# A change to a kernel

A Trainium2 kernel in raw Bass. Each change is traced through the code before it is run; then its result is given, and at the end why.

## The inputs

From the reference program:

~~~python
D_MODEL = 2048
BATCH = 1
SEQ = 512
DEPTH = 1
DEC_BATCH = 8
DEC_SEQ = 1
PAST_LEN = 1024
PAGE_SIZE = 128
MIX_WIDTH = D_MODEL
SSM_WIDTH = MIX_WIDTH // 2
ATTN_WIDTH = MIX_WIDTH - SSM_WIDTH
SSM_GROUP = 16
N_SSM_GROUPS = SSM_WIDTH // SSM_GROUP
SSM_STATE = 64
HEAD_DIM = 128
N_HEADS = ATTN_WIDTH // HEAD_DIM
D_IN = SSM_WIDTH + 3 * ATTN_WIDTH
DILATED_BRANCHES = ((128, 1), (512, 4), (2048, 16))
MAX_WINDOW = 2048
ROPE_THETA = 10000.0
N_EXPERT_GROUPS = 4
EXPERTS_PER_GROUP = 8
N_EXPERTS = N_EXPERT_GROUPS * EXPERTS_PER_GROUP
TOP_K = 2
EXPERT_FF = 512
MOE_BLOCK = 64
NORM_EPS = 1e-6
kernel_name = 'hymba_s5_dilated_hmoe_step'
F32 = jnp.float32
~~~

The reference program's inputs, by name, type and shape:

~~~text
x_prompt: float32 [1, 512, 2048]
x_sample: float32 [8, 1, 2048]
cache_k: float32 [1, 8, 1024, 8, 128]
cache_v: float32 [1, 8, 1024, 8, 128]
state_ssm_re: float32 [1, 8, 64, 64]
state_ssm_im: float32 [1, 8, 64, 64]
g_mix_norm: float32 [1, 2048]
w_in: float32 [1, 2048, 4096]
ssm_a_re: float32 [1, 64, 64]
ssm_a_im: float32 [1, 64, 64]
ssm_log_dt: float32 [1, 64]
ssm_b_re: float32 [1, 64, 64, 16]
ssm_b_im: float32 [1, 64, 64, 16]
ssm_c_re: float32 [1, 64, 16, 64]
ssm_c_im: float32 [1, 64, 16, 64]
ssm_d: float32 [1, 64, 16]
w_glu: float32 [1, 1024, 1024]
g_ssm_out: float32 [1, 1024]
g_attn_out: float32 [1, 1024]
w_out: float32 [1, 2048, 2048]
g_ffn_norm: float32 [1, 2048]
w_router_group: float32 [1, 2048, 4]
b_router_group: float32 [1, 4]
w_router_expert: float32 [1, 2048, 4, 8]
b_router_expert: float32 [1, 4, 8]
w_expert_gate: float32 [1, 32, 2048, 512]
w_expert_up: float32 [1, 32, 2048, 512]
w_expert_down: float32 [1, 32, 512, 2048]
g_final: float32 [2048]
~~~

## The kernel

This version passes the check below. Parts that the changes do not touch are left out, as marked.

~~~python
from contextlib import ExitStack
import concourse.bass as bass
from concourse import mybir
F32 = mybir.dt.float32
F16 = mybir.dt.float16
U32 = mybir.dt.uint32
ALU = mybir.AluOpType
ACT = mybir.ActivationFunctionType
X = mybir.AxisListType.X
P = 128
DM = 2048
KT_D = DM // P
SEQ, NS = 512, 8
T = SEQ + NS
# ... lines 15 to 20 left out
NE, EPG, NG, FF = 32, 8, 4, 512
CAP = 96
MAXB = -(-T // CAP)
NOV = (2 * T) // CAP
NBLK = NE + NOV
LISTG = 7
# ... lines 27 to 31 left out
BIG = 4096.0
def layout():
    at, off = {}, 0
    for name, n in (("ident", P), ("ones", P), ("rstd", T), ("cos", T), ("sin", T), ("gmix", 16), ("gso", 8),
                    ("gao", 8), ("gffn", 16), ("dskip", 8), ("lr", 64), ("li", 64), ("lamp", 64), ("coef", 64),
                    ("prod", 64), ("vsamp", 64), ("eps", 1), ("stat", 64), ("upper", P)):
        at[name] = off
# ... lines 39 to 45 stand in the diff
    return at
def build(nc, t):
    at = layout()
    ctx = ExitStack()
    with ctx:
        arena_t = ctx.enter_context(nc.sbuf_tensor("arena", [P, at["end"]], F32))
        psum_t = ctx.enter_context(nc.psum_tensor("psum", [P, 8 * 512], F32))
        arena = arena_t[:, :]
        ps = psum_t[:, :].rearrange("p (b n) -> p b n", b=8)
        def sem(name):
            return ctx.enter_context(nc.semaphore(name))
        def view(off, n):
            return arena[:, off:off + n]
        def region(name, n, shift=0):
            return view(at[name] + shift, n)
        def dram(name, shape):
            return nc.dram_tensor(name, shape, F32, kind="Internal").ap()
        h_rows = dram("h_rows", (T, DM))
        x2_rows = dram("x2_rows", (T, DM))
        y_rows = dram("y_rows", (2 * T, DM))
        ident, ones = region("ident", P), region("ones", P)
        rstd, cos, sin = region("rstd", T), region("cos", T), region("sin", T)
        gmix, gso, gao, gffn = region("gmix", 16), region("gso", 8), region("gao", 8), region("gffn", 16)
# ... lines 69 to 74 left out
        eps = region("eps", 1)
# ... lines 76 to 108 left out
        soff = at["A"] + 16384
        smp_key = view(soff, 128)
        smp_soft = view(soff + 128, 257)
        smp_mult = view(soff + 400, 257)
        smp_pt = view(soff + 660, 128)
        smp_diag = view(soff + 790, 64)
        smp_new = view(soff + 860, 64)
        glu_t = view(soff + 924, 2 * T).rearrange("p (s n) -> p s n", s=2)
        glu_q = view(soff + 1964, 2 * T).rearrange("p (s n) -> p s n", s=2)
        z2 = k
# ... lines 119 to 132 stand in the diff
              view(slots[4], 8192).rearrange("p (k n) -> p k n", k=16)]
        wd = view(slots[2], 8192).rearrange("p (k n) -> p k n", k=4)
        s_x = [sem(f"x_loaded{c}") for c in range(4)]
# ... lines 136 to 151 left out
        s_act = sem("act_chain")
# ... lines 153 to 175 left out
        s_stp, s_stpc, s_spv, s_so = sem("sample_probs_t"), sem("sample_probs_t_copied"), sem("sample_pv"), sem("sample_o")
# ... lines 177 to 180 left out
        s_zrt, s_ort = sem("z_root"), sem("o_root")
        s_mix = sem("mix_ready")
        s_x2l = sem("x_reloaded")
        s_op, s_x2 = sem("outproj_ready"), sem("x2_ready")
# ... lines 185 to 191 stand in the diff
        s_ml = sem("logits_zeroed")
        s_ra, s_rb = sem("router_act"), sem("router_dve")
# ... lines 194 to 201 stand in the diff
        s_z0 = sem("rows_zeroed")
        s_fin, s_fq, s_fr, s_fo = sem("final_loaded"), sem("final_sumsq"), sem("final_root"), sem("final_ready")
        s_fst = [sem(f"final_stored{j}") for j in range(2)]
# ... lines 205 to 210 stand in the diff
            def __call__(self, n):
# ... lines 212 to 229 stand in the diff
        rv16 = keep(5 * NBLK).bitcast(F16).rearrange("p (t b c) -> p t b c", t=5, c=2)
# ... lines 231 to 246 stand in the diff
        u3 = u[:, :, 0:SEQ].rearrange("p t (c j) -> p t c j", j=CHUNK)
        fx = [view(slots[0] + 6144 * b, DM) for b in range(2)]
        fy = [view(slots[0] + 6144 * b + DM, 2 * DM).rearrange("p (j n) -> p j n", j=2) for b in range(2)]
        fjunk, fg = view(slots[2], DM), view(slots[2] + DM, DM)
        fstat = stat[:, 0:10].rearrange("p (s n) -> p s n", s=2)
        TOKS = [P, P, P, P, NS]
# ... lines 253 to 258 left out
        def overflow_blocks(eng):
            eng.wait_ge(s_idx, NBLK // LISTG)
            return eng.value_load(ovexp_i[0:1, NOV:NOV + 1], min_val=0, max_val=NOV)
        def first(n):
            return type(n) is int and n == 0
        def blocks(eng, body):
# ... lines 265 to 269 left out
            more = overflow_blocks(eng)
# ... lines 271 to 277 left out
        def _(sp):
            for c in range(4):
                sp.dma_start(xg[:, 4 * c:4 * c + 4, :], t["x_cols"][:, 4 * c:4 * c + 4, :]).then_inc(s_x[c], 16)
                if c == 0:
                    sp.dma_start(view(0, 2 * P), t["c_mats"]).then_inc(s_const, 16)
                    sp.dma_start(region("gmix", 56), t["g_cols"]).then_inc(s_const, 16)
                    sp.dma_start(par, t["ssm_par"]).then_inc(s_par, 16)
            sp.dma_start(view(at["cos"], 2 * T), t["c_rope"]).then_inc(s_rc, 16)
            def load_w(n, src):
                sp.dma_start(wring[:, n % 2].rearrange("p k n -> p (k n)"), src).then_inc(s_w[n % 2], 16)
# ... lines 288 to 291 left out
            with sp.Fori(1, 16) as it:
                for j in range(2):
                    sp.wait_ge(s_proj, it * 2 + (j - 1))
                    sp.dma_start(wring[:, j].rearrange("p k n -> p (k n)"),
                                 t["w_in"][bass.ds(it * 2 + j, 1)].rearrange("o p n -> (o p) n")
                                 ).then_inc(s_w[j], 16)
            sp.wait_ge(s_rope, 16)
# ... lines 299 to 304 stand in the diff
            sp.dma_start(view(tail, 1024), t["c_branch"]).then_inc(s_attc, 16)
            sp.wait_ge(s_vout, 16)
            sp.wait_ge(s_vr, 8)
# ... lines 308 to 327 left out
            for b in range(4, NS):
                sp.wait_ge(s_skey, b - 3)
                sp.dma_start(kc[:, b % 4].rearrange("p h n -> p (h n)"), t["k_cache"][b]).then_inc(s_kc[b % 4], 16)
            for b in range(4, NS):
                sp.wait_ge(s_spv, b - 3)
# ... lines 333 to 348 stand in the diff
                sp.dma_start(wu[j], t["w_up"][bass.ds(e, 1)].rearrange("o (p k) n -> (o p) k n", k=16)
                             ).then_inc(s_e["u"][j], 16)
            def down(e):
# ... lines 352 to 389 stand in the diff
                if i >= 2:
                    sp.wait_ge(s_fo, i - 1)
                    sp.dma_start(t["y_out"][P * (i - 2):P * (i - 1), :], fx[b]).then_inc(s_fst[b], 16)
                    sp.wait_ge(s_fst[b], 16 * (i // 2))
                sp.dma_start(fx[b][0:n], x2_rows[P * i:P * i + n, :]).then_inc(s_finl[b], 16)
# ... lines 395 to 397 left out
            for i in (3, 4):
                n = TOKS[i]
# ... lines 400 to 406 left out
            sp.wait_ge(s_hst, 16 * 5)
        @block.tensor
        def _(pe):
            mm = pe.matmul
# ... lines 411 to 424 left out
            def proj(j, count, freed):
                pe.wait_ge(s_w[j], count)
                if freed is not None:
                    pe.wait_ge(*freed)
                product(j, lambda kk: wring[:, j, kk, :], lambda kk: xg[:, kk, :], 0, 16).then_inc(s_proj, 1)
# ... lines 430 to 541 left out
            for n in range(8):
# ... lines 543 to 546 left out
                product(n, lambda kk: gw[:, kk, :], lambda kk: u[:, kk, :], 0, 8).then_inc(s_glu, 1)
# ... lines 548 to 563 left out
            mm(ps[0:64, 7, 2 * P:2 * P + 1], prod, ones[:, 0:1], start=True, stop=True).then_inc(s_ssm, 1)
# ... lines 565 to 567 left out
            mm(ps[:, 6, P:P + 64], ones[0:64, :], smp_diag[0:64, :], start=True, stop=True).then_inc(s_stp, 1)
            pe.wait_ge(s_stpc, 1)
            for b in range(NS):
                pe.wait_ge(s_vc[b % 4], 16 * (b // 4 + 1))
                for h in range(NH):
                    for f in range(2):
                        c = 8 * b + h
                        last = mm(ps[:, 7, c:c + 1], vc[:, b % 4, f, P * h:P * (h + 1)],
                                  smp_pt[:, 64 * f + c:64 * f + c + 1], start=(f == 0), stop=(f == 1))
                last.then_inc(s_spv, 1)
            for n in range(8):
# ... lines 579 to 584 stand in the diff
                    pe.wait_ge(s_ort, 1)
                    pe.wait_ge(s_mix, 16)
                if n >= 2:
# ... lines 588 to 609 stand in the diff
                    last = mm(ps[:, 1, 32 * i:32 * (i + 1)], upper16 if ii == i else ones16, m16[:, ii, :],
# ... lines 611 to 631 stand in the diff
                    last.then_inc(s_xt, 1)
            def expert(n, j, it):
                pe.wait_ge(s_e["g"][j], it * 16 + 16)
                pe.wait_ge(s_xte, n * 4 + 4)
# ... lines 636 to 663 stand in the diff
            A = act.activation
            act.wait_ge(s_set, 1)
# ... lines 666 to 668 left out
            for c in range(4):
# ... lines 670 to 672 left out
                A(sq[:, c % 2], xg[:, 4 * c:4 * c + 4, :], ACT.Square).then_inc(s_sq, 1)
# ... lines 674 to 681 left out
            A(halves(rstd), ps[:, 4:6, 0:HALF], ACT.Sqrt, bias=eps, scale=1.0 / DM).then_inc(s_root, 1)
            act.wait_ge(s_ldve, 2)
            A(tmp[5], tmp[4], ACT.Sin).then_inc(s_lact, 1)
            A(tmp[6], tmp[4], ACT.Sin, scale=0.5).then_inc(s_lact, 1)
            act.wait_ge(s_bw, 1)
            for n in range(4):
                ri, c0, bank = n // 2, 4 * (n % 2), 4 * (1 - n % 2)
                act.wait_ge(s_inj, 4 * (n + 1))
                for r in range(4):
                    A(xs[:, ri, 4 * c0 + r:4 * c0 + r + 13:4, 1:NCH + 1],
                      ps[:, bank + r, :].rearrange("p (c n) -> p c n", c=4), ACT.Copy).then_inc(s_injev, 1)
            act.wait_ge(s_inj, 20)
            for r in range(4):
                A(xns[:, :, r:r + 29:4, :], ps[:, 4 + r, 0:16 * NS].rearrange("p (r c n) -> p r c n", r=2, c=8),
                  ACT.Copy).then_inc(s_injev, 1)
            for m in range(24):
# ... lines 698 to 706 left out
                A(halves(rope_in[:, m % 2, 0]), pair(m), ACT.Copy).then_inc(s_qev, 1)
            for n in range(8):
# ... lines 709 to 711 left out
                A(vrows[:, n // 2, 512 * (n % 2):512 * (n % 2 + 1)], ps[:, 4 + n % 4, :], ACT.Copy).then_inc(s_vrev, 1)
            def exps(a):
                act.wait_ge(s_mx, a + 1)
                w = P * (a % 4 + 1)
                A(sc[:, a % 2, 0:w], sc[:, a % 2, 0:w], ACT.Exp, bias=stat[:, a:a + 1], scale=SCALE).then_inc(s_exp, 1)
            def turned(a):
# ... lines 718 to 721 left out
                A(pt[:, qt, 0:qt + 1, :], ps[:, 4 + a % 2, 0:P * (qt + 1)].rearrange("p (j n) -> p j n", n=P),
                  ACT.Copy).then_inc(s_ptev, 1)
            def head_out(h):
                act.wait_ge(s_o, h + 1)
                A(q[:, h, 0:SEQ], ps[:, 6 + h % 2, :], ACT.Copy).then_inc(s_oev, 1)
# ... lines 727 to 740 left out
            for ct in range(8):
                act.wait_ge(s_y, ct + 1)
                A(u[:, ct, 0:SEQ], ps[:, 2 * (ct % 2), :], ACT.Gelu_apprx_tanh)
                A(u[:, ct, SEQ:T], ps[:, 2 * (ct % 2) + 1, 0:NS], ACT.Gelu_apprx_tanh).then_inc(s_z, 1)
            def squares(n, src, ready, count, freed, freed_at, done):
                act.wait_ge(ready, count)
                if freed_at > 0:
                    act.wait_ge(freed, freed_at)
                A(glu_q[:, n % 2], src[:, n, :], ACT.Square).then_inc(done, 1)
# ... lines 750 to 757 left out
            act.wait_ge(s_skey, NS)
            A(smp_key, ps[:, 6, 0:128], ACT.Copy).then_inc(s_skev, 1)
            act.wait_ge(s_smx, 1)
            A(smp_soft[0:64], smp_soft[0:64], ACT.Exp, bias=stat[0:64, 40:41], scale=SCALE).then_inc(s_sexp, 1)
            act.wait_ge(s_zss, 8)
            A(halves(rz), ps[:, 4:6, 0:HALF], ACT.Sqrt, bias=eps, scale=1.0 / (8 * P)).then_inc(s_zrt, 1)
            act.wait_ge(s_stp, 1)
            A(smp_pt, ps[:, 6, 0:128], ACT.Copy)
            A(smp_new, ps[:, 6, P:P + 64], ACT.Copy).then_inc(s_stpc, 1)
            for n in range(8):
# ... lines 768 to 804 stand in the diff
                A(fjunk[0:n], fx[i % 2][0:n], ACT.Square, accum_out=fstat[0:n, 0, i:i + 1]).then_inc(s_fq, 1)
                act.wait_ge(s_fq, i + 1)
                A(fstat[0:n, 0, i:i + 1], fstat[0:n, 0, i:i + 1], ACT.Sqrt, bias=eps[0:n], scale=1.0 / DM
                  ).then_inc(s_fr, 1)
        @block.gpsimd
        def _(pool):
            chain = [0]
            def link(ins):
                chain[0] += 1
                ins.then_inc(s_pool, 1)
                pool.wait_ge(s_pool, chain[0])
# ... lines 816 to 834 left out
            pool.wait_ge(s_rc, 16)
# ... lines 836 to 870 left out
            pool.wait_ge(s_cw, 1)
            pool.memset(stat[:, 63:64], 0.0).then_inc(s_lagc, 1)
# ... lines 873 to 896 stand in the diff
            tt, ts, stt = dve.tensor_tensor, dve.tensor_scalar, dve.scalar_tensor_tensor
            chain = [0]
            def link(ins):
                chain[0] += 1
                ins.then_inc(s_dve, 1)
                dve.wait_ge(s_dve, chain[0])
            dve.memset(eps, EPS).then_inc(s_set, 1)
# ... lines 904 to 912 left out
            ts(tmp[4], tmp[4], 3.1415925, -3.1415925, ALU.min, ALU.max).then_inc(s_ldve, 1)
# ... lines 914 to 918 left out
            dve.reciprocal(rstd, rstd).then_inc(s_rstd, 1)
# ... lines 920 to 935 left out
            for n in range(8):
                dve.wait_ge(s_proj, n + 1)
                tt(halves(u[:, n]), pair(n), halves(rstd), ALU.mult).then_inc(s_uev, 1)
                if n == 0:
# ... lines 940 to 958 left out
                    ts(lam_cross[:, 1], f, -1.0, None, ALU.mult).then_inc(s_ldve, 1)
# ... lines 960 to 965 left out
            with dve.Fori(0, NCH // 4) as it:
                for s in range(4):
                    done = it * 16 + (4 * s + 1)
                    dve.wait_ge(s_scan, done)
                    tt(scan_t[:, 0], column(it * 4 + s), lam_same, ALU.mult).then_inc(s_scan, 1)
                    tt(scan_t[:, 1, ::-1], column(it * 4 + s), lam_cross, ALU.mult).then_inc(s_scan, 1)
                    dve.wait_ge(s_scan, done + 1)
                    tt(scan_t[:, 2], scan_t[:, 0], column(it * 4 + (s + 1)), ALU.add).then_inc(s_scan, 1)
                    dve.wait_ge(s_scan, done + 3)
                    tt(column(it * 4 + (s + 1)), scan_t[:, 2], scan_t[:, 1], ALU.add).then_inc(s_scan, 1)
# ... lines 976 to 992 left out
            tt(prod.rearrange("p (b h) -> p b h", b=NS), sample(q), sample(k), ALU.mult).then_inc(s_samp, 1)
            dve.tensor_copy(vsamp.rearrange("p (b h) -> p b h", b=NS), sample(v)).then_inc(s_samp, 1)
            def mask(a):
# ... lines 996 to 1003 left out
                ts(stat[:, a:a + 1], stat[:, a:a + 1], -SCALE, None, ALU.mult).then_inc(s_mx, 1)
            def weights(a):
                w = P * (a % 4 + 1)
                dve.wait_ge(s_exp, a + 1)
                link(stt(sc[:, a % 2, 0:w], sc[:, a % 2, 0:w], 1.0, branch_n[:, 512 - w:512], ALU.mult, ALU.mult,
                         accum_out=stat[:, 32 + a % 2:33 + a % 2]))
                link(dve.reciprocal(stat[:, 34 + a % 2:35 + a % 2], stat[:, 32 + a % 2:33 + a % 2]))
                ts(sc[:, a % 2, 0:w], sc[:, a % 2, 0:w], stat[:, 34 + a % 2:35 + a % 2], None, ALU.mult).then_inc(s_p, 1)
# ... lines 1012 to 1017 left out
                weights(a)
            dve.wait_ge(s_lagc, 2)
# ... lines 1020 to 1025 stand in the diff
                tt(z2[:, n], u[:, n], glu_t[:, n % 2], ALU.mult).then_inc(s_z2, 1)
            soft, st = smp_soft[0:64], stat[0:64]
            dve.wait_ge(s_ssm, 1)
            link(dve.tensor_copy(soft, ps[0:64, 7, 0:257]))
            link(dve.tensor_reduce(st[:, 41:42], soft, X, ALU.max))
            ts(st[:, 40:41], st[:, 41:42], -SCALE, None, ALU.mult).then_inc(s_smx, 1)
            dve.wait_ge(s_attc, 32)
            dve.wait_ge(s_sexp, 1)
            link(stt(soft, soft, 1.0, smp_mult[0:64], ALU.mult, ALU.mult, accum_out=st[:, 42:43]))
            link(dve.reciprocal(st[:, 43:44], st[:, 42:43]))
            link(ts(soft, soft, st[:, 43:44], None, ALU.mult))
            ts(smp_diag[0:64], ident[0:64, 0:64], soft[:, 256:257], None, ALU.mult).then_inc(s_spr, 1)
            dve.wait_ge(s_zrt, 1)
            link(dve.reciprocal(rz, rz))
            for n in range(8):
                stt(z2[:, n], z2[:, n], gso[:, n:n + 1], rz, ALU.mult, ALU.mult).then_inc(s_mix, 1)
            dve.wait_ge(s_stpc, 1)
            dve.wait_ge(s_spv, NS)
            link(tt(smp_new, smp_new, vsamp, ALU.mult))
            link(tt(smp_new, ps[:, 7, 0:64], smp_new, ALU.add))
            dve.tensor_copy(sample(q), smp_new.rearrange("p (b h) -> p b h", b=NS)).then_inc(s_so, 1)
            dve.wait_ge(s_ort, 1)
            link(dve.reciprocal(ro, ro))
            for n in range(8):
                stt(q[:, n], q[:, n], gao[:, n:n + 1], ro, ALU.mult, ALU.mult).then_inc(s_mix, 1)
            dve.wait_ge(s_x2l, 16)
# ... lines 1052 to 1073 stand in the diff
                return ap.unsqueeze(1).to_broadcast([P, 5, n])
            def first_max(src, n, m, lower, index, hot):
                link(dve.tensor_reduce(m, src, X, ALU.max))
                link(tt(lower, src, full(m, n), ALU.is_lt))
                link(stt(lower, lower, 1000.0, every(iota_b[:, 0:n], n), ALU.mult, ALU.add))
                link(dve.tensor_reduce(index, lower, X, ALU.min))
                link(tt(hot, every(iota_b[:, 0:n], n), full(index, n), ALU.is_equal))
            gmax, gidx, gsum, gate1, m1, ex, e1, m2, e2 = S5c[0], S5c[1], S5c[2], S5c[3], S5c[4], S5c[5], S5c[6], S5c[7], S5c[8]
            lg = logit[:, :, 0:NG]
# ... lines 1083 to 1123 left out
            for j, (hot, e) in enumerate(((L32[2], e1), (L32[5], e2))):
# ... lines 1125 to 1138 left out
                link(ts(w_, w_, 1.0, None, ALU.add))
                link(tt(w_, w_, valid, ALU.mult))
                link(ts(S5c[16], tok, 2.0, float(1 + j), ALU.mult, ALU.add))
                link(tt(B42[0], every(iota_b, NBLK), full(o_, NBLK), ALU.is_equal))
                link(tt(B42[1], B42[0], full(w_, NBLK), ALU.mult))
                link(tt(posblk, posblk, B42[1], ALU.add))
                link(tt(B42[1], B42[0], full(S5c[16], NBLK), ALU.mult))
                link(tt(B42[2], B42[2], B42[1], ALU.add))
# ... lines 1147 to 1188 stand in the diff
                b = i % 2
                dve.wait_ge(s_finl[b], 32 * (i // 2 + 1))
                for j in range(2):
                    ins = stt(fx[b][0:n], fy[b][0:n, j, :], gate_w[0:n, i, j:j + 1], fx[b][0:n], ALU.mult, ALU.add)
# ... lines 1193 to 1196 left out
                link(dve.reciprocal(fstat[0:n, 1, i:i + 1], fstat[0:n, 0, i:i + 1]))
                stt(fx[b][0:n], fx[b][0:n], fstat[0:n, 1, i:i + 1], fg[0:n], ALU.mult, ALU.mult).then_inc(s_fo, 1)
# ... lines 1199 to 1205 left out
def constants():
# ... lines 1207 to 1224 left out
    c["c_router"] = np.concatenate([np.tile(np.arange(NBLK), (P, 1)), np.tile(np.arange(1, CAP + 1), (P, 1)),
                                    tok < T, np.minimum(tok, T)], 1).astype(np.float32)
    return c
def host_inputs(a):
# ... lines 1229 to 1263 left out
    rows = key_positions(a["cache_k"].shape[2])[0]
# ... lines 1265 to 1267 left out
    wr = np.concatenate([a["w_router_group"][0], a["w_router_expert"][0].reshape(DM, NE)], 1)
# ... lines 1269 to 1295 left out
~~~

## The check

Each version is built for the chip and then run in the instruction-level simulator with its race detector on. The run must end, and the outputs must be finite and agree with the reference within bounds. A version can fail by a data race, a semaphore race, a deadlock, NaN or inf, wrong values, a read of memory that it has not written, or a refusal by the build. The simulator fills memory that was never written with NaN and refuses most reads of bytes that still belong to an earlier tile.

## Change 1, to the kernel above

~~~diff
--- before.py
+++ after.py
@@ -39,7 +39,7 @@
         off += n
     off = 2600
     for name, n in (("A", 16 * T), ("R", 11664), ("W", 4096), ("U", 8 * T), ("Q", 8 * T), ("K", 8 * T),
-                    ("V", 8 * T), ("X", 9280)):
+                    ("V", 8 * T), ("X", 9792)):
         at[name] = off
         off += n
     at["end"] = off
@@ -119,14 +119,16 @@
         rz, ro = view(soff + 3004, T), region("rstd", T)
         x2 = xg
         ms = at["R"]
-        x2row, hrow, grep = view(ms, DM), view(ms + DM, DM), view(ms + 2 * DM, DM)
+        x2row = view(ms, 4 * DM).rearrange("p (i n) -> p i n", i=4)
+        x2_of = [x2row[:, i, :] for i in range(4)] + [region("V", DM, 512)]
+        rowjunk = region("V", 512)
         ro_at = at["cos"]
-        xrow = view(ms, DM)
-        xtr = view(ms + DM, 3072).rearrange("p (s k n) -> p s k n", s=2, k=16)
-        sil = view(ms + 5120, 384)
-        actt = view(ms + 5504, 384).rearrange("p (m n) -> p m n", m=4)
-        yrow = view(ms + 5888, DM)
-        slots = [at["R"] + 8912 + 8192 * j for j in range(4)] + [at["A"]]
+        xrow = [view(ms + DM * j, DM) for j in range(2)]
+        xtr = view(ms + 4096, 1536).rearrange("p (k n) -> p k n", k=16)
+        sil = view(ms + 5632, 384)
+        actt = view(ms + 6016, 384).rearrange("p (m n) -> p m n", m=4)
+        yrow = view(ms + 6400, DM)
+        slots = [at["R"] + 9424 + 8192 * j for j in range(4)] + [at["A"]]
         wg = [view(slots[0], 8192).rearrange("p (k n) -> p k n", k=16),
               view(slots[3], 8192).rearrange("p (k n) -> p k n", k=16)]
         wu = [view(slots[1], 8192).rearrange("p (k n) -> p k n", k=16),
@@ -185,7 +187,7 @@
         s_rc = sem("router_const_loaded")
         s_gwr = sem("router_weights_ready")
         s_tr, s_trev = sem("x2_transposed"), sem("x2_rows_ready")
-        s_rss, s_rrs = sem("row_sumsq"), sem("row_rstd")
+        s_rss, s_rrt, s_rrs = sem("row_sumsq"), sem("row_root"), sem("row_rstd")
         s_hr = sem("h_row_ready")
         s_x2st, s_hst = sem("x2_stored"), sem("h_stored")
         s_lg = sem("logits_psum")
@@ -194,8 +196,8 @@
         s_pos, s_posc = sem("positions_psum"), sem("positions_copied")
         s_sel, s_lst, s_idx = sem("selection_ready"), sem("lists_psum"), sem("indices_ready")
         s_e = {n: [sem(f"{n}_loaded{j}") for j in range(c)] for n, c in (("g", 2), ("u", 2), ("d", 1))}
-        s_ic = sem("index_column_ready")
-        s_gat, s_sct = sem("rows_gathered"), sem("rows_scattered")
+        s_ig, s_is = sem("gather_index_ready"), sem("scatter_index_ready")
+        s_gat, s_sct = [sem(f"rows_gathered{j}") for j in range(2)], sem("rows_scattered")
         s_xt, s_xte = sem("x_transposed"), sem("x_t_ready")
         s_ga, s_up, s_si, s_ac = sem("gate_psum"), sem("up_psum"), sem("silu_ready"), sem("act_ready")
         s_dn, s_yv = sem("down_psum"), sem("y_ready_rows")
@@ -205,6 +207,7 @@
         s_finl = [sem(f"final_loaded{j}") for j in range(2)]
         s_held = sem("pool_waited")
         s_gf = sem("g_final_loaded")
+        s_gt = sem("g_ffn_table_loaded")
         class Cols:
             def __init__(self, base):
                 self.at = base
@@ -212,18 +215,20 @@
                 self.at += n
                 return view(self.at - n, n)
         col = Cols(ro_at)
+        row_part = col(20).rearrange("p (i g) -> p i g", g=4)
         row_sum, row_rstd = col(5), col(5)
         wr = col(576).rearrange("p (k n) -> p k n", k=16)
         rbias = col(36)
         iota_b, iota_s, valid, tok = col(NBLK), col(CAP), col(5), col(5)
-        router_const = view(ro_at + 622, NBLK + CAP + 10)
+        router_const = view(ro_at + 642, NBLK + CAP + 10)
         logit = col(180).rearrange("p (t n) -> p t n", t=5)
-        keep = Cols(ms + 5888 + DM)
+        keep = Cols(ms + 6400 + DM)
         gate_w = keep(10).rearrange("p (t j) -> p t j", t=5)
-        idx_g = keep(NBLK + 1).bitcast(U32)
+        idx_g = keep(NBLK + 2).bitcast(U32)
         idx_s = keep(NBLK + 1).bitcast(U32)
         idx_now = keep(4).bitcast(U32)
-        novt = keep(1)
+        none = keep(2 * LISTG)
+        gtab = keep(16)
         ovexp = keep(NOV)
         ovexp_i = keep(NOV + 1).bitcast(U32)
         posblk = keep(5 * NBLK).rearrange("p (t b) -> p t b", t=5)
@@ -231,16 +236,16 @@
         upper16 = keep(64).bitcast(F16)
         ones16 = keep(64).bitcast(F16)
         m16 = keep(80).bitcast(F16).rearrange("p (t e) -> p t e", t=5)
-        assert keep.at <= ms + 8912 + 1, keep.at - ms
-        sel16 = view(ms + 5888, 1680).bitcast(F16).rearrange("p (t b s) -> p t b s", t=5, b=LISTG)
-        rt = Cols(ms)
+        assert keep.at <= ms + 9424, keep.at - ms
+        rt = Cols(at["A"])
+        sel16 = [c.bitcast(F16).rearrange("p (t b s) -> p t b s", t=5, b=LISTG) for c in (yrow[:, 0:1680], rt(1680))]
         L32 = [rt(160).rearrange("p (t e) -> p t e", t=5) for _ in range(8)]
         B42 = [rt(5 * NBLK).rearrange("p (t b) -> p t b", t=5) for _ in range(5)]
         S5c = [rt(5) for _ in range(24)]
         E32 = [rt(32) for _ in range(8)]
         G20 = [rt(20).rearrange("p (t g) -> p t g", t=5) for _ in range(4)]
         ovt, ovt2 = (rt(NOV * NE).rearrange("p (o e) -> p o e", o=NOV) for _ in range(2))
-        assert rt.at <= ms + 3 * DM
+        assert rt.at <= at["R"]
         assert col.at <= at["gmix"]
         glu_w = region("W", 4096).rearrange("p (s n) -> p s n", s=4)
         y3 = [ps[:, 2 * b, :].rearrange("p (c j) -> p c j", j=CHUNK) for b in range(2)]
@@ -299,6 +304,10 @@
             sp.dma_start(t["k_out"], k).then_inc(s_kout, 16)
             sp.wait_ge(s_rope, 24)
             sp.dma_start(t["v_out"], v).then_inc(s_vout, 16)
+            sp.dma_start(view(ro_at + 30, 576), t["w_router"]).then_inc(s_rc, 16)
+            sp.dma_start(rbias, t["b_router"].to_broadcast([P, 36])).then_inc(s_rc, 16)
+            sp.dma_start(router_const, t["c_router"]).then_inc(s_rc, 16)
+            sp.dma_start(region("upper", P), t["c_upper"]).then_inc(s_rc, 16)
             sp.wait_ge(s_proj, 32)
             sp.wait_ge(s_state, 1)
             sp.dma_start(cw[:, 0], t["ssm_c"]).then_inc(s_c, 16)
@@ -333,16 +342,19 @@
                 sp.dma_start(vc[:, b % 4].rearrange("p f n -> p (f n)"), t["v_cache"][b]).then_inc(s_vc[b % 4], 16)
             sp.wait_ge(s_spv, NS)
             sp.dma_start(x2, t["x_cols"]).then_inc(s_x2l, 16)
+            def store_x2(g):
+                c = slice(512 * g, 512 * (g + 1))
+                sp.wait_ge(s_trev, 5 * (g + 1))
+                sp.dma_start(x2_rows[0:SEQ, c].rearrange("(i p) n -> p i n", p=P), x2row[:, 0:4, c]
+                             ).then_inc(s_x2st, 16)
+                sp.dma_start(x2_rows[SEQ:T, c], x2_of[4][0:NS, c]).then_inc(s_x2st, 16)
             for n in range(2, 16):
+                if n % 4 == 3 and n > 4:
+                    store_x2(n // 4 - 1)
                 sp.wait_ge(s_op, n - 1)
                 load_w(n, t["w_out"][n])
-            sp.wait_ge(s_mix, 16)
-            sp.dma_start(view(ro_at + 10, 576), t["w_router"]).then_inc(s_rc, 16)
-            sp.dma_start(rbias, t["b_router"].to_broadcast([P, 36])).then_inc(s_rc, 16)
-            sp.dma_start(router_const, t["c_router"]).then_inc(s_rc, 16)
-            sp.dma_start(grep, t["g_ffn"].to_broadcast([P, DM])).then_inc(s_rc, 16)
-            sp.dma_start(region("upper", P), t["c_upper"]).then_inc(s_rc, 16)
-            def gate_up(e, j):
+            store_x2(3)
+            def gate(e, j):
                 sp.dma_start(wg[j], t["w_gate"][bass.ds(e, 1)].rearrange("o (p k) n -> (o p) k n", k=16)
                              ).then_inc(s_e["g"][j], 16)
             def up(e, j):
@@ -352,38 +364,45 @@
                 sp.dma_start(wd, t["w_down"][bass.ds(e, 1)].rearrange("o (k p) n -> p (o k) n", k=4)
                              ).then_inc(s_e["d"][0], 16)
             sp.wait_ge(s_op, 16)
-            gate_up(0, 0)
+            gate(0, 0)
+            for i, n in enumerate(TOKS):
+                sp.wait_ge(s_hr, i + 1)
+                sp.dma_start(h_rows[P * i:P * i + n, :], x2_of[i][0:n]).then_inc(s_hst, 16)
+            sp.dma_start(gtab, t["g_ffn"].rearrange("o (p k) -> (o p) k", k=16)).then_inc(s_gt, 16)
+            sp.wait_ge(s_hst, 16 * 5)
             up(0, 0)
             down(0)
-            gate_up(1, 1)
-            for i, n in enumerate(TOKS):
-                sp.wait_ge(s_trev, 4 * (i + 1))
-                sp.dma_start(x2_rows[P * i:P * i + n, :], x2row[0:n, :]).then_inc(s_x2st, 16)
-                sp.wait_ge(s_hr, i + 1)
-                sp.dma_start(h_rows[P * i:P * i + n, :], hrow[0:n, :]).then_inc(s_hst, 16)
-            sp.wait_ge(s_lg, 5)
+            for j in range(2):
+                sp.wait_ge(s_gat[j], 16)
+            gate(1, 1)
+            sp.wait_ge(s_lst, NBLK // LISTG)
             up(1, 1)
-            sp.wait_ge(s_dn, 1)
-            down(1)
-            def loads(e, j, it):
-                sp.wait_ge(s_ga, it * 2 + (j - 1))
-                gate_up(e, j)
-                sp.wait_ge(s_up, it * 2 + (j - 1))
-                up(e, j)
-                sp.wait_ge(s_dn, it * 2 + j)
-                down(e)
-            with sp.Fori(1, NE // 2) as it:
+            def loads(m, j):
+                sp.wait_ge(s_ga, m + 1)
+                gate(m + 2, j)
+                sp.wait_ge(s_up, m + 1)
+                up(m + 2, j)
+                sp.wait_ge(s_dn, m * 4 + 4)
+                down(m + 1)
+            with sp.Fori(0, NE // 2 - 1) as it:
                 for j in range(2):
-                    loads(it * 2 + j, j, it)
+                    loads(it * 2 + j, j)
+            sp.wait_ge(s_dn, 4 * (NE - 1))
+            down(NE - 1)
             more = overflow_blocks(sp)
             with sp.Fori(NE // 2, NBLK // 2) as it:
                 for j in range(2):
                     with sp.If(it * 2 + (j - NE) < more):
                         e = sp.value_load(ovexp_i[0:1, bass.ds(it * 2 + (j - NE), 1)], min_val=0, max_val=NE - 1)
-                        loads(e, j, it)
-            sp.wait_ge(s_dn, more + NE)
+                        sp.wait_ge(s_ga, it * 2 + (j - 1))
+                        gate(e, j)
+                        sp.wait_ge(s_up, it * 2 + (j - 1))
+                        up(e, j)
+                        sp.wait_ge(s_dn, it * 8 + 4 * j)
+                        down(e)
+            sp.wait_ge(s_dn, more * 4 + 4 * NE)
             sp.wait_ge(s_sct, more * 16 + 16 * NE)
-            sp.wait_ge(s_x2st, 16 * 5)
+            sp.wait_ge(s_x2st, 16 * 8)
             sp.dma_start(fg, t["g_final"].to_broadcast([P, DM])).then_inc(s_gf, 16)
             for i, n in enumerate(TOKS):
                 b = i % 2
@@ -579,6 +598,26 @@
                 if n == 0:
                     pe.wait_ge(s_sig, 8)
                 sum_sq(n, s_osq, s_oss, 0)
+            def rows_of_x2(g):
+                pe.wait_ge(s_x2, 4 * g + 4)
+                if g == 0:
+                    pe.wait_ge(s_zrt, 1)
+                    pe.wait_ge(s_so, 1)
+                    pe.wait_ge(s_gwr, 1)
+                for i, n in enumerate(TOKS):
+                    b = 5 * g + i
+                    if b >= 3:
+                        pe.wait_ge(s_trev, b - 2)
+                    for m in range(4):
+                        last = pe.transpose(ps[0:n, 4 + b % 3, P * m:P * (m + 1)],
+                                            x2[:, 4 * g + m, P * i:P * i + n], ident)
+                    last.then_inc(s_tr, 1)
+                for i, n in enumerate(TOKS):
+                    for kk in range(4 * g, 4 * g + 4):
+                        last = mm(ps[0:n, 7, 36 * i:36 * (i + 1)], x2[:, kk, P * i:P * i + n], wr[:, kk, :],
+                                  start=(kk == 0 and i == 0), stop=(kk == 15), skip_group_check=True)
+                if g == 3:
+                    last.then_inc(s_lg, 1)
             for n in range(16):
                 pe.wait_ge(s_w[n % 2], 16 * (20 + n // 2 + 1))
                 if n == 0:
@@ -588,22 +627,9 @@
                     pe.wait_ge(s_x2, n - 1)
                 product(n, lambda kk: wring[:, n % 2, kk, :],
                         lambda kk: z2[:, kk, :] if kk < 8 else q[:, kk - 8, :], 0, 16).then_inc(s_op, 1)
-            pe.wait_ge(s_x2, 16)
-            pe.wait_ge(s_zrt, 1)
-            pe.wait_ge(s_so, 1)
-            pe.wait_ge(s_gwr, 1)
-            for i, n in enumerate(TOKS):
-                for g in range(4):
-                    if i:
-                        pe.wait_ge(s_trev, 4 * (i - 1) + g + 1)
-                    for m in range(4):
-                        last = pe.transpose(ps[0:n, 4 + g, P * m:P * (m + 1)],
-                                            x2[:, 4 * g + m, P * i:P * i + n], ident)
-                    last.then_inc(s_tr, 1)
-                for kk in range(16):
-                    last = mm(ps[0:n, 0, 36 * i:36 * (i + 1)], x2[:, kk, P * i:P * i + n], wr[:, kk, :],
-                              start=(kk == 0), stop=(kk == 15))
-                last.then_inc(s_lg, 1)
+                if n % 4 == 0 and n:
+                    rows_of_x2(n // 4 - 1)
+            rows_of_x2(3)
             pe.wait_ge(s_rb, 1)
             for i in range(6):
                 for ii in range(min(i, 4) + 1):
@@ -611,21 +637,21 @@
                               start=(ii == 0), stop=(ii == min(i, 4)))
             last.then_inc(s_pos, 1)
             pe.wait_ge(s_trev, 20)
-            for g in range(NBLK // LISTG):
+            def lists(g):
                 pe.wait_ge(s_sel, g + 1)
                 if g >= 2:
                     pe.wait_ge(s_idx, g - 1)
                 for b in range(LISTG):
                     for i in range(5):
-                        last = mm(ps[0:CAP, 4 + g % 2, 2 * b:2 * b + 2], sel16[:, i, b, :],
+                        last = mm(ps[0:CAP, 4 + g % 2, 2 * b:2 * b + 2], sel16[g % 2][:, i, b, :],
                                   rv16[:, i, LISTG * g + b, :], start=(i == 0), stop=(i == 4))
                 last.then_inc(s_lst, 1)
-            def turn_rows(n, j, count):
-                pe.wait_ge(s_gat, n * 16 + 16)
-                rows = xrow[0:CAP, :].rearrange("p (m k) -> p k m", k=16)
+            def turn_rows(n, j, it):
+                pe.wait_ge(s_gat[j], it * 16 + 16)
+                rows = xrow[j][0:CAP, :].rearrange("p (m k) -> p k m", k=16)
                 for g in range(4):
-                    if count is not None or g >= 2:
-                        pe.wait_ge(s_xte, (0 if count is None else count) + (g - 1))
+                    if not first(n) or g >= 2:
+                        pe.wait_ge(s_xte, n * 4 + (g - 1))
                     for m in range(5 * g, min(5 * g + 5, 16)):
                         last = pe.transpose(ps[:, g % 2, CAP * (m - 5 * g):CAP * (m - 5 * g + 1)], rows[:, m, :],
                                             ident[0:CAP, 0:CAP])
@@ -636,28 +662,32 @@
                 for m in range(4):
                     for kk in range(16):
                         last = mm(ps[:, 2, CAP * m:CAP * (m + 1)], wg[j][:, kk, P * m:P * (m + 1)],
-                                  xtr[:, j, kk, :], start=(kk == 0), stop=(kk == 15))
+                                  xtr[:, kk, :], start=(kk == 0), stop=(kk == 15))
                 last.then_inc(s_ga, 1)
+                if first(n):
+                    for g in range(3, NBLK // LISTG):
+                        lists(g)
                 pe.wait_ge(s_e["u"][j], it * 16 + 16)
                 for m in range(4):
                     for kk in range(16):
                         last = mm(ps[:, 3, CAP * m:CAP * (m + 1)], wu[j][:, kk, P * m:P * (m + 1)],
-                                  xtr[:, j, kk, :], start=(kk == 0), stop=(kk == 15))
+                                  xtr[:, kk, :], start=(kk == 0), stop=(kk == 15))
                 last.then_inc(s_up, 1)
-                turn_rows(n + 1, 1 - j, n * 4 + 4)
+                turn_rows(n + 1, 1 - j, it + j)
                 pe.wait_ge(s_e["d"][0], n * 16 + 16)
                 pe.wait_ge(s_ac, n + 1)
-                if not first(n):
+                if first(n):
+                    pe.wait_ge(s_idx, NBLK // LISTG)
+                else:
                     pe.wait_ge(s_yv, n * 4)
                 for c in range(4):
                     for kk in range(4):
                         last = mm(ps[0:CAP, 4 + c, :], actt[:, kk, :], wd[:, kk, 512 * c:512 * (c + 1)],
                                   start=(kk == 0), stop=(kk == 3))
-                    if c == 3:
-                        last.then_inc(s_dn, 1)
-                    last = None
-            pe.wait_ge(s_idx, NBLK // LISTG)
-            turn_rows(0, 0, None)
+                    last.then_inc(s_dn, 1)
+            for g in range(3):
+                lists(g)
+            turn_rows(0, 0, 0)
             blocks(pe, expert)
         @block.scalar
         def _(act):
@@ -768,37 +798,36 @@
                 squares(n, q, s_so, 1, s_oss, n - 1, s_osq)
             act.wait_ge(s_oss, 8)
             A(halves(ro), ps[:, 0:2, 0:HALF], ACT.Sqrt, bias=eps, scale=1.0 / (8 * P)).then_inc(s_ort, 1)
-            act.wait_ge(s_op, 16)
+            for b in range(20):
+                g, i = b // 5, b % 5
+                n = TOKS[i]
+                part = x2_of[i][0:n, 512 * g:512 * (g + 1)]
+                act.wait_ge(s_tr, b + 1)
+                A(part, ps[0:n, 4 + b % 3, :], ACT.Copy).then_inc(s_trev, 1)
+                act.wait_ge(s_trev, b + 1)
+                if b:
+                    act.wait_ge(s_rss, b)
+                A(rowjunk[0:n], part, ACT.Square, accum_out=row_part[0:n, i, g:g + 1]).then_inc(s_rss, 1)
+            act.wait_ge(s_rrs, 1)
+            A(row_sum, row_sum, ACT.Sqrt, bias=eps, scale=1.0 / DM).then_inc(s_rrt, 1)
+            act.wait_ge(s_rrs, 2)
+            act.wait_ge(s_x2st, 16 * 8)
             for i, n in enumerate(TOKS):
-                if i:
-                    act.wait_ge(s_hr, i)
-                    act.wait_ge(s_x2st, 16 * i)
-                    act.wait_ge(s_hst, 16 * i)
-                for g in range(4):
-                    act.wait_ge(s_tr, 4 * i + g + 1)
-                    A(x2row[0:n, 512 * g:512 * (g + 1)], ps[0:n, 4 + g, :], ACT.Copy).then_inc(s_trev, 1)
-                act.wait_ge(s_trev, 4 * i + 4)
-                A(hrow[0:n, :], x2row[0:n, :], ACT.Square, accum_out=row_sum[0:n, i:i + 1]).then_inc(s_act, 1)
-                act.wait_ge(s_act, i + 1)
-                A(row_sum[0:n, i:i + 1], row_sum[0:n, i:i + 1], ACT.Sqrt, bias=eps[0:n], scale=1.0 / DM
-                  ).then_inc(s_rss, 1)
+                A(x2_of[i][0:n], x2_of[i][0:n], ACT.Copy, scale=row_rstd[0:n, i:i + 1]).then_inc(s_hr, 1)
             act.wait_ge(s_ra, 1)
             A(G20[2], G20[2], ACT.Exp).then_inc(s_ra, 1)
             act.wait_ge(s_ra, 3)
             A(S5c[5], S5c[5], ACT.Exp).then_inc(s_ra, 1)
-            def rows_turned(n, j):
-                for g in range(4):
-                    act.wait_ge(s_xt, n * 4 + (g + 1))
-                    w = min(5, 16 - 5 * g)
-                    A(xtr[:, j, 5 * g:5 * g + w, :], ps[:, g % 2, 0:CAP * w].rearrange("p (k n) -> p k n", n=CAP),
-                      ACT.Copy).then_inc(s_xte, 1)
             def expert(n, j, it):
                 act.wait_ge(s_ga, n + 1)
                 if not first(n):
                     act.wait_ge(s_ac, n)
                 A(sil, ps[:, 2, 0:4 * CAP], ACT.Silu).then_inc(s_si, 1)
-                rows_turned(n + 1, 1 - j)
-            rows_turned(0, 0)
+                if not first(n):
+                    act.wait_ge(s_sct, n * 16)
+                for c in range(4):
+                    act.wait_ge(s_dn, n * 4 + (c + 1))
+                    A(yrow[0:CAP, 512 * c:512 * (c + 1)], ps[0:CAP, 4 + c, :], ACT.Copy).then_inc(s_yv, 1)
             more = blocks(act, expert)
             for i, n in enumerate(TOKS):
                 act.wait_ge(s_fin, i + 1)
@@ -873,24 +902,28 @@
             def held():
                 pool.sem_inc(s_held, 1)
             def gather(n, j):
-                pool.wait_ge(s_ic, n + 1)
+                pool.wait_ge(s_ig, n + 1)
                 held()
                 pool.indirect_dma_start(
-                    out=xrow[0:CAP, :], out_offset=None, in_=h_rows,
+                    out=xrow[j][0:CAP, :], out_offset=None, in_=h_rows,
                     in_offset=bass.IndirectOffsetOnAxis(ap=idx_now[0:CAP, j:j + 1], axis=0),
-                    bounds_check=T - 1, oob_is_err=False).then_inc(s_gat, 16)
+                    bounds_check=T - 1, oob_is_err=False).then_inc(s_gat[j], 16)
             def expert(n, j, it):
                 pool.wait_ge(s_xt, n * 4 + 4)
-                gather(n + 1, 1 - j)
+                gather(n + 2, j)
+                pool.wait_ge(s_is, n + 1)
                 pool.wait_ge(s_yv, n * 4 + 4)
                 held()
                 pool.indirect_dma_start(
                     out=y_rows, out_offset=bass.IndirectOffsetOnAxis(ap=idx_now[0:CAP, 2 + j:3 + j], axis=0),
                     in_=yrow[0:CAP, :], in_offset=None,
                     bounds_check=2 * T - 1, oob_is_err=False).then_inc(s_sct, 16)
-            pool.wait_ge(s_z0, 1)
             pool.wait_ge(s_hst, 16 * 5)
-            gather(0, 0)
+            for j in range(2):
+                pool.memset(xrow[j], 0.0).then_inc(s_z0, 1)
+            pool.wait_ge(s_z0, 2)
+            for j in range(2):
+                gather(j, j)
             blocks(pool, expert)
         @block.vector
         def _(dve):
@@ -1020,6 +1053,9 @@
             for ct in range(8):
                 last = stt(lagk[:, ct, 0, :], ident, dskip[:, ct:ct + 1], lagk[:, ct, 0, :], ALU.mult, ALU.add)
             last.then_inc(s_lagd, 1)
+            dve.wait_ge(s_rc, 16 * 5)
+            dve.memset(row_part, 0.0)
+            tt(wr, wr, gffn.unsqueeze(2).to_broadcast([P, 16, 36]), ALU.mult).then_inc(s_gwr, 1)
             dve.wait_ge(s_kout, 16)
             for n in range(8):
                 dve.wait_ge(s_sig, n + 1)
@@ -1052,22 +1088,19 @@
             for n in range(16):
                 dve.wait_ge(s_op, n + 1)
                 tt(halves(x2[:, n]), pair(n), halves(x2[:, n]), ALU.add).then_inc(s_x2, 1)
-            dve.wait_ge(s_rc, 16 * 6)
-            tt(wr, wr, gffn.unsqueeze(2).to_broadcast([P, 16, 36]), ALU.mult).then_inc(s_gwr, 1)
+            dve.wait_ge(s_rss, 20)
+            dve.tensor_reduce(row_sum, row_part, X, ALU.add).then_inc(s_rrs, 1)
+            link(dve.memset(logit, 0.0))
+            dve.wait_ge(s_rrt, 1)
+            dve.reciprocal(row_rstd, row_sum).then_inc(s_rrs, 1)
+            dve.wait_ge(s_rrs, 2)
+            dve.wait_ge(s_lg, 1)
             for i, n in enumerate(TOKS):
-                dve.wait_ge(s_rss, i + 1)
-                link(dve.reciprocal(row_rstd[0:n, i:i + 1], row_sum[0:n, i:i + 1]))
-                stt(hrow[0:n], x2row[0:n], row_rstd[0:n, i:i + 1], grep[0:n], ALU.mult, ALU.mult).then_inc(s_hr, 1)
-            link(dve.memset(logit, 0.0))
-            dve.wait_ge(s_lg, 5)
-            for i, n in enumerate(TOKS):
-                last = stt(logit[0:n, i, :], ps[0:n, 0, 36 * i:36 * (i + 1)], row_rstd[0:n, i:i + 1], rbias[0:n],
+                last = stt(logit[0:n, i, :], ps[0:n, 7, 36 * i:36 * (i + 1)], row_rstd[0:n, i:i + 1], rbias[0:n],
                            ALU.mult, ALU.add)
             link(last)
             dve.tensor_copy(upper16, region("upper", P))
             dve.memset(ones16, 1.0)
-            dve.wait_ge(s_x2st, 16 * 5)
-            dve.wait_ge(s_hst, 16 * 5)
             def full(ap, n):
                 return ap.unsqueeze(2).to_broadcast([P, 5, n])
             def every(ap, n):
@@ -1147,42 +1180,53 @@
             link(ts(S5c[17], tok, 1.0, None, ALU.add))
             dve.tensor_copy(rv16[:, :, :, 0:1], B42[2].unsqueeze(3))
             link(dve.tensor_copy(rv16[:, :, :, 1:2], full(S5c[17], NBLK).unsqueeze(3)))
-            dve.memset(idx_g[:, NBLK:NBLK + 1], int(BIG) - 1)
-            link(dve.memset(idx_s[:, NBLK:NBLK + 1], int(BIG) - 1))
+            link(dve.memset(idx_g[:, NBLK:NBLK + 2], int(BIG) - 1))
+            LG = NBLK // LISTG
+            dve.wait_ge(s_hst, 16 * 5)
             def select(g):
-                if g:
-                    dve.wait_ge(s_lst, g)
-                tt(sel16, iota_s.unsqueeze(1).unsqueeze(1).to_broadcast([P, 5, LISTG, CAP]),
+                if g >= 2:
+                    dve.wait_ge(s_lst, g - 1)
+                tt(sel16[g % 2], iota_s.unsqueeze(1).unsqueeze(1).to_broadcast([P, 5, LISTG, CAP]),
                    posblk[:, :, LISTG * g:LISTG * (g + 1)].unsqueeze(3).to_broadcast([P, 5, LISTG, CAP]),
                    ALU.is_equal).then_inc(s_sel, 1)
             def lists(g):
+                if g + 1 < LG:
+                    select(g + 1)
                 dve.wait_ge(s_lst, g + 1)
                 src = ps[0:CAP, 4 + g % 2, 0:2 * LISTG].rearrange("p (b c) -> p b c", c=2)
-                none = E32[5][0:CAP, 0:2 * LISTG].rearrange("p (b c) -> p b c", c=2)
-                link(ts(none, src, 0.0, BIG, ALU.is_equal, ALU.mult))
-                stt(idx_s[0:CAP, LISTG * g:LISTG * (g + 1)].unsqueeze(2), src[:, :, 0:1], -1.0, none[:, :, 0:1],
+                no = none[0:CAP].rearrange("p (b c) -> p b c", c=2)
+                link(ts(no, src, 0.0, BIG, ALU.is_equal, ALU.mult))
+                stt(idx_s[0:CAP, LISTG * g:LISTG * (g + 1)].unsqueeze(2), src[:, :, 0:1], -1.0, no[:, :, 0:1],
                     ALU.add, ALU.add)
-                stt(idx_g[0:CAP, LISTG * g:LISTG * (g + 1)].unsqueeze(2), src[:, :, 1:2], -1.0, none[:, :, 1:2],
+                stt(idx_g[0:CAP, LISTG * g:LISTG * (g + 1)].unsqueeze(2), src[:, :, 1:2], -1.0, no[:, :, 1:2],
                     ALU.add, ALU.add).then_inc(s_idx, 1)
                 dve.wait_ge(s_idx, g + 1)
-            for g in range(NBLK // LISTG):
-                select(g)
+            def rows_turned(n):
+                for g in range(4):
+                    dve.wait_ge(s_xt, n * 4 + (g + 1))
+                    w = min(5, 16 - 5 * g)
+                    tt(xtr[:, 5 * g:5 * g + w, :], ps[:, g % 2, 0:CAP * w].rearrange("p (k n) -> p k n", n=CAP),
+                       gtab[:, 5 * g:5 * g + w].unsqueeze(2).to_broadcast([P, w, CAP]), ALU.mult).then_inc(s_xte, 1)
+            select(0)
+            lists(0)
+            for j in range(2):
+                dve.tensor_copy(idx_now[0:CAP, j:j + 1], idx_g[0:CAP, j:j + 1]).then_inc(s_ig, 1)
+            lists(1)
+            lists(2)
+            dve.wait_ge(s_gt, 16)
+            rows_turned(0)
+            for g in range(3, LG):
                 lists(g)
-            def index_columns(n, j):
-                dve.tensor_copy(idx_now[0:CAP, j:j + 1], idx_g[0:CAP, bass.ds(n, 1)])
-                dve.tensor_copy(idx_now[0:CAP, 2 + j:3 + j], idx_s[0:CAP, bass.ds(n, 1)]).then_inc(s_ic, 1)
-            dve.memset(xrow, 0.0).then_inc(s_z0, 1)
-            index_columns(0, 0)
             def expert(n, j, it):
-                if not first(n):
-                    dve.wait_ge(s_sct, n * 16)
-                index_columns(n + 1, 1 - j)
+                dve.wait_ge(s_gat[j], it * 16 + 16)
+                dve.tensor_copy(idx_now[0:CAP, j:j + 1], idx_g[0:CAP, bass.ds(n + 2, 1)]).then_inc(s_ig, 1)
+                if type(n) is not int:
+                    dve.wait_ge(s_sct, n * 16 - 16)
+                dve.tensor_copy(idx_now[0:CAP, 2 + j:3 + j], idx_s[0:CAP, bass.ds(n, 1)]).then_inc(s_is, 1)
                 dve.wait_ge(s_si, n + 1)
                 dve.wait_ge(s_up, n + 1)
                 tt(actt.rearrange("p m n -> p (m n)"), sil, ps[:, 3, 0:4 * CAP], ALU.mult).then_inc(s_ac, 1)
-                dve.wait_ge(s_dn, n + 1)
-                for c in range(4):
-                    dve.tensor_copy(yrow[0:CAP, 512 * c:512 * (c + 1)], ps[0:CAP, 4 + c, :]).then_inc(s_yv, 1)
+                rows_turned(n + 1)
             blocks(dve, expert)
             dve.wait_ge(s_gf, 16)
             for i, n in enumerate(TOKS):
~~~

### Trace

1. Diff in order.
 - X grows by 512 columns.
 - `x2row` becomes four rows in R. A fifth row and `rowjunk` lie in V.
 - `xrow` is doubled, `xtr` is single, and `yrow` and `slots` shift.
 - Semaphores are added or split: `s_rrt`, `s_ig`/`s_is`, `s_gat[2]`, `s_gt`.
 - `row_part`, `gtab`, `none` and the second `sel16` are added. `rt` moves to A.
 - Router constants load early.
 - x2 stores go by column group, and expert loads are reordered.
 - PE interleaves `rows_of_x2` with the out-projection (banks 4-6 and 7), and `lists` is split.
 - ACT takes the y copies and the row scaling. DVE takes `rows_turned` and the gain.
 - Pool gathers two blocks ahead.

2. Space. The arena ends at 2600+8320+11664+4096+4160+3*4160+9792 = 53112 columns, or 212448 bytes. The Trainium skill's SBUF page gives about 208 KiB usable, so about 400 bytes remain. `slots[3]` ends at R+9424+32768 = R+42192 = 10920+42192 = 53112, the arena's end exactly. `keep` starts at R+8448 and uses 10+44+43+4+14+16+10+11+210+210+64+64+80 = 780, ending at 9228 under 9424. `rt` takes 1680+1280+1050+120+256+80+640 = 5106 of 8320. `col` ends at 970 of 1040. Everything fits.

3. Early router constants. Do they overwrite live `cos`? They are issued after `sp.wait_ge(s_rope, 24)`, when the rope is counted out. Offsets: 20+5+5 = 30 for `wr`, and 30+576+36 = 642 for `router_const`. Five increments reach 80 on `s_rc`: c_rope plus four. Pool's `s_rc` 16 belongs to c_rope. Whether an unprinted view also uses the cos columns cannot be told. `row_part` is cleared behind the 80, ahead of `s_gwr`.

4. PSUM during the out-projection. `pe.wait_ge(s_x2, n - 1)` keeps two pairs live. The definition of `pair` is left out; the previous transposes and the v products used 4-7 beside it. Bank 4/5: `s_zrt` covers ACT's read. Bank 6: PE passed `s_stpc`. Bank 7: `s_so` follows DVE's read of `ps[:, 7, 0:64]`. Block b=3 takes bank 4 and waits `s_trev` 1, block 0's copy; b=19 takes bank 5 and waits 17, which is block 16, also bank 5.

5. Does the logits' single start lose sums? `start=(kk == 0 and i == 0)` has M=128, so it clears all four quadrants of bank 7. The Trainium skill's PSUM page says a later matmul without the flag overwrites where the bit is clear and adds where it is set. Columns 36..71 at i=1, kk=0 overwrite, then accumulate through kk=15. No other start touches bank 7 until the down product, and DVE reads after `s_lg` 1. The sums hold.

6. Deadlock among PE, SP and ACT. At n=4 PE runs `rows_of_x2(0)`, needing `s_x2` 4. SP reaches `store_x2(0)` at n=7 with weights 0..6 loaded, so PE can get to n=4. At n=11 it needs group 1, run at PE n=8; at n=15 group 2, run at PE n=12. The last group follows both loops. `s_x2st` totals 4*2*16 = 128, as waited.

7. Row norm. ACT copies a part, waits `s_trev` and its previous `s_rss`, then squares, with the sum into `row_part`. Partitions 8..127 of i=4 keep the cleared zero. DVE reduces at 20, ACT takes the root at `s_rrs` 1, DVE the reciprocal at `s_rrt`, ACT scales at `s_rrs` 2 and `s_x2st` 128. Every in-place overwrite is behind its readers.

8. Overlaps of `x2row` (R..R+8192). Its last 128 columns are `smp_key` (A+16384 = R+8064), read by PE long before the group 3 transposes that precede the write. `xrow`, `yrow` and `xtr` reuse it: Pool's memset and DVE's `select(0)` both wait `s_hst` 80. `wd` spans 36728..44920, including V's fifth row (39672..41720); `down(0)` is behind SP's `s_hst` 80. `wg[0]` starts at R+9424, behind `s_op` 16.

9. `rt` on A. x2 was read by PE up to `s_lg` and by no store. `wu[1]` overwrites A from `up(1, 1)`, behind `s_lst` 6. By then the lists need only `none` and `idx_*` in `keep`, and PE has finished `sel16[1]`. Ordered.

10. Lists interleaved. DVE: `select(0)`, then `lists(0)` issues `select(1)` and waits `s_lst` 1; `lists(2)` issues `select(3)`, needing `s_lst` 2. PE runs lists 0,1,2, then `turn_rows(0)`, needing `s_gat[0]`, fed by `s_ig` 1 after `lists(0)`. DVE's `rows_turned(0)` supplies `s_xte` 4; PE gates block 0, then lists 3 (`s_sel` 4 already there), 4 (`s_sel` 5), 5 (`s_sel` 6, `s_idx` 4). No cycle. SP's wait for both gathers before `gate(1, 1)` needs nothing of block 1 but its gather.

11. Gather counts. `gather(n+2)` waits `s_ig` n+3: two initial plus n+1. DVE rewrites `idx_now` column j after `s_gat[j]` it*16+16, the gather of n. `turn_rows(n+1, 1-j, it+j)`: n=0 waits slot 1 for 16; n=1 waits slot 0 for 32, gather 2. Pool refills `xrow[j]` after `s_xt` 4n+4. `idx_g` has two spare columns at 4095, beyond `T - 1`.

12. Single `xtr`. PE's turn of n+1 follows both products of n, and the skill's TensorE page says matmuls complete in program order; `s_xt` thus covers the readers. Turn banks for n=1: g=0 waits `s_xte` 3 (g=2 of block 0, bank 0), g=1 waits 4. Bank 2 and 3 reuse by n+1 waits `s_xte` 4n+8, issued by DVE after `s_si` and its own product.

13. y path. ACT waits `s_sct` 16n before writing `yrow`; PE waits `s_yv` 4n before banks 4-7, and `s_idx` 6 at n=0. Scatter n waits `s_is` n+1 and `s_yv` 4n+4. DVE rewrites its index after `s_sct` 16(n-1), scatter n-2. Scatters never overlap.

14. Loads. `loads(m, j)` refills on `s_ga` m+1 and `s_up` m+1; `down(m+1)` at `s_dn` 4m+4. m ends at 29, then `down(31)` at 124. Overflow n waits n-1, n-1 and 4n. The end waits 4*(32+more).

15. Gain. Column m*16+k of a row lands at partition m, slice k; `gtab` is `o (p k)`, as the gate weights are. The multiply has one PSUM input. h is now x2*rstd, so the product equals the former one.

16. Forecast: no fault stands in the printed lines. The riskiest new access is the interleaved logits in bank 7, closed by the one bank-wide start and `s_so`. Doubt remains over early use of the cos columns and the unprinted `pair` and `blocks`.

Verdict before the run: it passes the check (chance of passing: 80 in 100).

### Result

The version passed the check.

## Why change 1 passed

A near version failed with a semaphore race:

~~~text
SemaphoreRace: PE (I-3242) waits for semaphore $209 rows_gathered >= 16, which can be met by Pool (I-5515) (incremented it to 16) and also by Pool (I-5520) (incremented it to 32): on hardware the wait may pass after either.
~~~

From that version to this one:

~~~diff
--- before.py
+++ after.py
@@ -198,5 +198,5 @@
         s_e = {n: [sem(f"{n}_loaded{j}") for j in range(c)] for n, c in (("g", 2), ("u", 2), ("d", 1))}
         s_ig, s_is = sem("gather_index_ready"), sem("scatter_index_ready")
-        s_gat, s_sct = sem("rows_gathered"), sem("rows_scattered")
+        s_gat, s_sct = [sem(f"rows_gathered{j}") for j in range(2)], sem("rows_scattered")
         s_xt, s_xte = sem("x_transposed"), sem("x_t_ready")
         s_ga, s_up, s_si, s_ac = sem("gate_psum"), sem("up_psum"), sem("silu_ready"), sem("act_ready")
@@ -373,5 +373,6 @@
             up(0, 0)
             down(0)
-            sp.wait_ge(s_gat, 16 * 2)
+            for j in range(2):
+                sp.wait_ge(s_gat[j], 16)
             gate(1, 1)
             sp.wait_ge(s_lst, NBLK // LISTG)
@@ -615,5 +616,5 @@
                     for kk in range(4 * g, 4 * g + 4):
                         last = mm(ps[0:n, 7, 36 * i:36 * (i + 1)], x2[:, kk, P * i:P * i + n], wr[:, kk, :],
-                                  start=(kk == 0), stop=(kk == 15), skip_group_check=True)
+                                  start=(kk == 0 and i == 0), stop=(kk == 15), skip_group_check=True)
                 if g == 3:
                     last.then_inc(s_lg, 1)
@@ -646,6 +647,6 @@
                                   rv16[:, i, LISTG * g + b, :], start=(i == 0), stop=(i == 4))
                 last.then_inc(s_lst, 1)
-            def turn_rows(n, j):
-                pe.wait_ge(s_gat, n * 16 + 16)
+            def turn_rows(n, j, it):
+                pe.wait_ge(s_gat[j], it * 16 + 16)
                 rows = xrow[j][0:CAP, :].rearrange("p (m k) -> p k m", k=16)
                 for g in range(4):
@@ -673,5 +674,5 @@
                                   xtr[:, kk, :], start=(kk == 0), stop=(kk == 15))
                 last.then_inc(s_up, 1)
-                turn_rows(n + 1, 1 - j)
+                turn_rows(n + 1, 1 - j, it + j)
                 pe.wait_ge(s_e["d"][0], n * 16 + 16)
                 pe.wait_ge(s_ac, n + 1)
@@ -687,5 +688,5 @@
             for g in range(3):
                 lists(g)
-            turn_rows(0, 0)
+            turn_rows(0, 0, 0)
             blocks(pe, expert)
         @block.scalar
@@ -907,5 +908,5 @@
                     out=xrow[j][0:CAP, :], out_offset=None, in_=h_rows,
                     in_offset=bass.IndirectOffsetOnAxis(ap=idx_now[0:CAP, j:j + 1], axis=0),
-                    bounds_check=T - 1, oob_is_err=False).then_inc(s_gat, 16)
+                    bounds_check=T - 1, oob_is_err=False).then_inc(s_gat[j], 16)
             def expert(n, j, it):
                 pool.wait_ge(s_xt, n * 4 + 4)
@@ -1218,5 +1219,5 @@
                 lists(g)
             def expert(n, j, it):
-                dve.wait_ge(s_gat, n * 16 + 16)
+                dve.wait_ge(s_gat[j], it * 16 + 16)
                 dve.tensor_copy(idx_now[0:CAP, j:j + 1], idx_g[0:CAP, bass.ds(n + 2, 1)]).then_inc(s_ig, 1)
                 if type(n) is not int:
~~~

The easiest place to break is the pair of gathers now in flight together: Pool runs `for j in range(2): gather(j, j)` with no completion wait between them. The near version counted both on one `s_gat`. Its message names a PE wait on `rows_gathered >= 16` that I-5515 (to 16) or I-5520 (to 32) can meet; likely these are the two opening gathers.

The message supplies the checker's rule. The Trainium skill's DMA page gives the chip's reason: two DMAs in flight on one semaphore can fill each other's count, so one semaphore is needed per in-flight slot.

Here `s_gat` has one semaphore per slot, and `turn_rows` waits `pe.wait_ge(s_gat[j], it * 16 + 16)`. Within a slot, gather n+2 follows `s_ig` n+3, which DVE raises only after its own wait on gather n. Pool also waits `s_xt` n*4+4, which PE raises after passing its wait. So increments to 16 and 32 of one slot are ordered.

The near diff also corrects the logits start. With `start=(kk == 0)`, the skill's PSUM page has each later token tile clear bits of earlier columns, so group 1 would overwrite group 0's sums there. The message does not report that fault; its outcome was not run separately. `start=(kk == 0 and i == 0)` removes it.

The trace in hindsight. Step 11 decided it, tracing `turn_rows` per slot: slot 1 waits 16, slot 0 then 32, and the refill follows `s_xt` 4n+4. It never stated that the two opening gathers are unordered, which makes the split necessary. Step 5 closed the other near fault, the bank-wide clear. Recounts agree: 53112 columns (212448 bytes), `keep` 780, `rt` 5106, `col` 970, `s_x2st` 128. Steps 3 and 4 rested partly on left-out lines. For the simulator, the pass settles the doubts in step 16 about the cos columns, `pair` and `blocks`; it settles nothing about the chip.

To carry over. When a change puts a second DMA in flight ahead of the first one's wait, check that each in-flight slot whose completion is waited for alone has its own semaphore and that a slot's next DMA is ordered after the waits on its previous one or after that one's completion.
